# A change to a kernel

A Trainium2 kernel in raw Bass. Each change is traced through the code before it is run; then its result is given, and at the end why.

## The inputs

From the reference program:

~~~python
D_MODEL = 1024
BATCH = 1
SEQ = 256
DEPTH = 1
HEAD_DIM = 64
BLOCK_Q = 128
N_SB_HEADS = 4
DIL_PATTERNS = ((128, 1), (512, 4), (2048, 16))
N_DIL_GROUPS = len(DIL_PATTERNS)
N_DIL_HEADS = 4
N_FOX_HEADS = 4
N_DIFF_HEADS = 4
DIFF_QK_DIM = HEAD_DIM // 2
N_BRANCH = 4
BRANCH_WIDTH = 4 * HEAD_DIM
D_FF = 4 * D_MODEL
RMS_EPS = 1e-6
N_ALIBI = N_DIL_GROUPS * N_DIL_HEADS + N_DIFF_HEADS
SB_W = N_SB_HEADS * HEAD_DIM
DIL_W = N_DIL_GROUPS * N_DIL_HEADS * HEAD_DIM
FOX_W = N_FOX_HEADS * HEAD_DIM
DIFF_QK_W = N_DIFF_HEADS * 2 * DIFF_QK_DIM
DIFF_V_W = N_DIFF_HEADS * HEAD_DIM
GATE_W = N_BRANCH * D_MODEL
SPLIT_SIZES = (SB_W,) * 3 + (DIL_W,) * 3 + (FOX_W,) * 3 + (N_FOX_HEADS,) + (DIFF_QK_W, DIFF_QK_W, DIFF_V_W) + (GATE_W,)
D_IN = sum(SPLIT_SIZES)
SPLIT_OFFSETS = tuple(sum(SPLIT_SIZES[:i + 1]) for i in range(len(SPLIT_SIZES) - 1))
D_MIX = D_MODEL
ATTN_WIDTH = D_MIX // 2
CONV_WIDTH = D_MIX - ATTN_WIDTH
N_HEADS = 8
CONV_KERNEL = 31
MOBA_BLOCK = 256
def setup_inputs(seed=0):
    out = dict(first_inputs(seed))
    for name, value in second_inputs(seed + 1).items():
        if name != "x":
            out[name + "_2"] = value
    return out
def setup_inputs(seed=0):
    import zlib
    import numpy as np
    out = dict(_drawn_inputs(seed))
    spreads = {}
    factors = {'lambda_k1': 2.991,
     'lambda_q2': 5.798,
     'lambda_k2': 5.549,
     'norm1_g_2': 5.032,
     'glu_b_2': 5.659,
     'q_norm_g_2': 8.0,
     'k_norm_g_2': 8.0,
     'dw_b_2': 10.284,
     'conv_ln_g_2': 18.052,
     'conv_ln_b_2': 20.333,
     'norm2_g_2': 3.906}
    for name, (base, spread) in spreads.items():
        noise = np.random.default_rng([zlib.crc32(name.encode()), seed]).standard_normal(out[name].shape)
        drawn = base * np.exp(spread * noise) if base else spread * noise
        out[name] = __import__('jax').numpy.asarray(drawn.astype(out[name].dtype))
    for name, factor in factors.items():
        out[name] = (out[name] * factor).astype(out[name].dtype)
    return out
~~~

## The kernel

This version passes the check below. Parts that the changes do not touch are left out, as marked.

~~~python
import concourse.bass as bass
from concourse import mybir
from contextlib import ExitStack
F32 = mybir.dt.float32
F32R = mybir.dt.float32r
ALU = mybir.AluOpType
ACT = mybir.ActivationFunctionType
AX = mybir.AxisListType
D = 1024
S = 256
EPS = 1e-6
DFF1 = 4096
DFF2 = 2816
NRAW = 4
NSPL = 4
NPC = 4
NEG = -1e30
SLOPES = [2.0 ** (-8.0 * i / 16) for i in range(1, 17)]
SL_DIL = [SLOPES[0:4], SLOPES[8:12], SLOPES[12:16]]
SL_DIFF = SLOPES[4:8]
PAR = {}
CST = {}
def _layout():
    n = 0
    for name, w in (("g_mlp", 8), ("g_fin", 8), ("g_n1", 8), ("g_n2", 8), ("glu_b", 8),
                    ("dw_w", 124), ("dw_b", 4), ("ln_g", 4), ("ln_b", 4), ("b_f", 4), ("lam", 128),
                    ("g_diff", 64), ("dwb_ph", 4)):
        PAR[name] = (n, w)
        n += w
    PAR["_n"] = n
    n = 0
    for name, w in (("ident", 128), ("g_mix", 8), ("maskF", 256)):
        CST[name] = (n, w)
        n += w
    CST["_n0"] = n
    n = 0
    for name, w in (("DD", 1536), ("MB", 384), ("UO", 256), ("LG", 128)):
        CST[name] = (n, w)
        n += w
    CST["_n1"] = n
_layout()
CH1 = [(0, 512), (512, 512), (1024, 512), (1536, 512), (2048, 512), (2560, 512), (3072, 512),
       (3584, 260), (3844, 512), (4356, 256)] + [(4612 + 512 * i, 512) for i in range(8)]
PAIRS = {0: [(0, "qk", 0, 0.125), (256, "qk", 2, 1.0)],
         1: [(0, "v", 0, None), (256, "qk", 4, 0.125)],
         2: [(0, "qk", 6, 0.125), (256, "qk", 8, 0.125)],
         3: [(0, "qk", 12, 1.0), (256, "qk", 14, 1.0)],
         4: [(0, "qk", 10, 1.0), (256, "v", 256, None)],
         5: [(0, "v", 512, None), (256, "v", 768, None)],
         6: [(0, "qk", 16, 0.125), (256, "qk", 18, 1.0)],
         7: [(0, "v", 1024, None)],
         8: [(0, "qk", 20, 32 ** -0.5), (256, "qk", 22, 1.0)],
         9: [(0, "v", 1280, None)]}
CLS = (2, 3, 5)
QP = [(c, col, dst, sc) for c in range(10) for col, kind, dst, sc in PAIRS[c] if kind == "qk"]
VP = {6: (13, 14, 15, 16), 8: (17, 18, 19, 20), 10: (21, 22, 22, 23), 16: (29, 30, 31, 32),
      18: (33, 34, 35, 36), 20: (41, 42, 43, 44), 22: (45, 46, 47, 48)}
CH2 = [(2048, 512), (1536, 512), (0, 512), (512, 512), (1024, 512)]
HC2 = [4, 4, 4, 4, 4, 2]
W_ACC = {(0, 0): 3, (1, 0): 4, (0, 1): 7, (1, 1): 0}
# ... lines 61 to 135 left out
    def wait_ge(self, sem, v):
        if v > self.had.get(sem.num, 0):
            self.e.wait_ge(sem, v)
            self.had[sem.num] = v
# ... lines 140 to 142 left out
def build(nc, ctx, x_d, xt_d, w_in, w_br, w_out, w_up, w_dn, w_in2, w_out2, w_g2, w_u2, w_gu, w_d2, par_d, par2_d, cst_d, tw_d, out_d):
    def sb(name, shape, dt=F32, c=ctx):
        return c.enter_context(nc.sbuf_tensor(name, shape, dt))
# ... lines 146 to 159 left out
    with ExitStack() as r1:
        qk2T = sb("qk2T", [128, 12, S], c=r1)
    with ExitStack() as r2:
        Bhi = sb("Bhi", [128, 8, S], F32R, c=r2)
        Blo = sb("Blo", [128, 8, S], F32R, c=r2)
        gap = ExitStack()
        with ExitStack() as r5:
            LGr = sb("LGr", [128, 128], F32R, c=r5)
        gates = sb("gates", [128, 2, 4096], c=gap)
        r1 = ExitStack()
        qkB = sb("qkB", [128, 8, S], c=r1)
        V = sb("V", [128, 2, 1536], c=r1)
        Sb = sb("Sb", [128, 2, 768], c=r1)
        with ExitStack() as r5:
            LH = sb("LH", [128, 2, 768], F32R, c=r5)
        PT = sb("PT", [128, 2, 768], c=r1)
        cs1 = sb("cs1", [128, N1], c=r1)
        nlf = sb("nlf", [128, 2, 128], c=r1)
        r1.close()
        r3 = ExitStack()
        r4 = ExitStack()
        hhi = sb("hhi", [128, 2, 4, S], F32R, c=r4)
        hlo = sb("hlo", [128, 2, 4, S], F32R, c=r4)
        hT = sb("hT", [128, 2, 4, S], c=r4)
        r4.close()
        tw = sb("tw", [128, 3, 2048], c=r3)
        ust = sb("ust", [128, 2, 2, 512], c=r3)
        V2 = sb("V2", [128, 2, 512], c=r3)
        tg = sb("tg", [128, 2, 512], c=r3)
        rope = sb("rope", [128, 2, 256], c=r3)
# ... lines 190 to 196 stand in the diff
        PT2 = sb("PT2", [128, 2, 512], c=g2)
        S2 = sb("S2", [128, 3, 384], c=g2)
        odd = sb("odd", [128, 2, 144], c=g2)
        g2.close()
    b = [ctx.enter_context(nc.psum_tensor(f"b{i}", [128, 512], F32)) for i in range(3)]
    SS = ctx.enter_context(nc.psum_tensor("SS", [128, 1024], F32))
    TT = ctx.enter_context(nc.psum_tensor("TT", [128, 1024], F32))
    OO = ctx.enter_context(nc.psum_tensor("OO", [128, 512], F32))
    bank = {0: b[0][:], 1: b[1][:], 2: b[2][:], 3: SS[:, 0:512], 4: SS[:, 512:1024],
            5: TT[:, 0:512], 6: TT[:, 512:1024], 7: OO[:]}
    def sem(name):
        return ctx.enter_context(nc.semaphore(name))
    d_raw = [sem(f"d_raw{i}") for i in range(NRAW)]
    d_piece = [sem(f"d_piece{i}") for i in range(4 * NPC)]
    d_xt = [sem(f"d_xt{i}") for i in range(5)]
    d_cs0, d_gain = sem("d_cs0"), sem("d_gain")
    d_x0, d_x1, d_par, d_cst, d_cs1, d_par2, d_tw, d_tw3, d_hp, d_out = [
        sem(n) for n in ("d_x0", "d_x1", "d_par", "d_cst", "d_cs1", "d_par2", "d_tw", "d_tw3", "d_hp",
                         "d_out")]
    s_mm, s_xt, s_tp = sem("s_mm"), sem("s_xt"), sem("s_tp")
    s_sz, s_sc, s_spv = sem("s_sb_scores"), sem("s_sb_sums"), sem("s_sb_pv")
    s_z, s_t, s_o, s_fc = sem("s_scores"), sem("s_pturn"), sem("s_pv"), sem("s_fsum")
    s_ut, s_rt, s_cp = sem("s_uturn"), sem("s_rturn"), sem("s_convpe")
    s_az, s_at, s_ap, s_l1, s_l2 = sem("s_a_scores"), sem("s_a_turn"), sem("s_a_pv"), sem("s_ln1"), sem("s_ln2")
    s_hi, s_xh, s_ev, s_sq = sem("s_whi"), sem("s_xhi"), sem("s_evac"), sem("s_squares")
    s_lx, s_tpa, s_sl, s_sx = sem("s_lamexp"), sem("s_pair_act"), sem("s_sb_ln"), sem("s_sb_exp")
    s_e, s_pc, s_fl, s_sig, s_up = sem("s_exp"), sem("s_pcopy"), sem("s_fln"), sem("s_sigmoid"), sem("s_relu2")
    s_gs, s_rq, s_q2, s_ae, s_ac = sem("s_glusig"), sem("s_rsq"), sem("s_qk2"), sem("s_a_exp"), sem("s_a_copy")
    s_aw, s_ln, s_sg, s_u2 = sem("s_a_write"), sem("s_lnsilu"), sem("s_silu"), sem("s_gateup")
    s_ph = sem("s_phases")
# ... lines 227 to 235 left out
    s_ug, s_rv, s_am, s_al, s_ca, s_cf, s_lv = [
# ... lines 237 to 246 left out
    def pcol(name, i=0, n=1):
        o, w = PAR[name]
        return par[:, o + i:o + i + n]
    ident = cst[:, 0:128]
# ... lines 251 to 348 left out
    XG = {key: i for i, key in enumerate(k for k in X if k[0] in ("N1", "N2", "N3"))}
    RS = {key: i for i, key in enumerate(["r1", "d0", "d1", "r2", "r3", "r4", "q0", "q1", "q2", "q3", "l0", "l1", "r5"])}
    SQ = {key: i for i, key in enumerate([("x", t) for t in range(2)] + [("N1", t, n) for t, n in ORD]
                                         + [("N2", t, n) for t, n in ORD]
                                         + [("N3", t, n) for t, n in ORD])}
    def sum_split(h):
        return LH[:, h % 2, 0:384], LH[:, h % 2, 384:768]
    nsq = nlf[:].rearrange("p t x -> p (t x)")
    mhalf = stat(16)
    ss1, r1v = stat(2), stat(2)
    roots = stat(4)
    r1_, r1q = roots[:, 0:4:2], roots[:, 1:4:2]
    r1d = stat(2)
    VS = PT[:, :, 512:768]
    lamt, lame, lam, nlam, lscr = stat(2), stat(2), stat(1), stat(1), stat(64)
    ff, lf, cumq, e1 = stat(8), stat(8), stat(8), stat(8)
    stat_l = [stat(1) for _ in range(8)]
    stat_m = [stat(2) for _ in range(8)]
    stat_s = [stat(2) for _ in range(8)]
    lc = [stat(1) for _ in range(8)]
    rs4, rv4, rr4 = [stat(4) for _ in range(2)], [stat(4) for _ in range(2)], [stat(4) for _ in range(2)]
    o2, o3, o4, o5 = stat(4), stat(4), stat(4), stat(4)
    smx = {k: (stat(2), stat(2), stat(2)) for k in ("r2", "r3", "r4", "r5")}
    r2_, r3_, r5_ = smx["r2"][2], smx["r3"][2], smx["r5"][2]
    r3s, r4_ = stat(2), stat(2)
    gg = stat(8)
    rqn = [stat(8) for _ in range(2)]
    rp8, rpv, rpr = [stat(8) for _ in range(4)], [stat(8) for _ in range(4)], [stat(8) for _ in range(4)]
    bs, mv, lnv, lnr = [[stat(n) for _ in range(2)] for n in (6, 2, 1, 1)]
    r1c, r1cq = rpv[3][:, 0:4:2], rpv[3][:, 1:4:2]
# ... lines 379 to 385 stand in the diff
    BG1, BG2 = timetable1(), timetable2()
    x_v = x_d.rearrange("(t p) d -> p t d", p=128)
    xt_v = xt_d.rearrange("(k p) s -> p k s", p=128)
    xT = ys[:].rearrange("p t d -> p (t d)").rearrange("p (k s) -> p k s", k=8)
    XP = [(0, 1), (1, 2), (2, 4), (4, 6), (6, 8)]
    XIN = {k: i for i, (a, z_) in enumerate(XP) for k in range(a, z_)}
    o_v = out_d.rearrange("(t p) d -> p t d", p=128)
    qB4 = qkB[:].rearrange("p (r a) q -> p r a q", r=2)
    KTILE = {2: 8, 10: 4, 12: 6, 14: 10, 18: 8, 22: 4}
    def qk_parts(dst):
        if dst in KTILE:
            return [(slice(0, 128), qkA[:, KTILE[dst]:KTILE[dst] + 2, :])]
        if dst == 20:
            return [(slice(32 * b, 32 * b + 32), qB4[32 * b:32 * b + 32, :, b, :]) for b in range(4)]
        if dst == 4:
            return [(slice(64 * b, 64 * b + 64), qB4[64 * b:64 * b + 64, :, 2 * b, :]) for b in range(2)]
        return [(slice(64 * b, 64 * b + 64), qkA[64 * b:64 * b + 64, 2 * b:2 * b + 2, :]) for b in range(2)]
    def dil_cols(qb):
        m = 128 * (qb + 1)
        return [(0, m), (m, m // 2), (m + m // 2, m // 2)]
    def fox_k(h):
        return qkA[:, 8 + h // 2 if h % 2 else 6 + 4 * (h // 2), :]
    def pair_done(dst):
        if dst in VP:
            return s_vt, list(VP).index(dst) + 1
        side = [q[2] for q in QP if q[2] not in VP and (q[2] // 2) % 2 == (dst // 2) % 2]
        return (s_tpd, s_tpa)[(dst // 2) % 2], side.index(dst) + 1
    TP = {i: n for n, i in enumerate(i for i, q in enumerate(QP) if q[2] not in VP)}
    def read_out(c):
        mine = [i for i, q in enumerate(QP) if q[0] <= c]
# ... lines 416 to 452 left out
    def _(e):
# ... lines 454 to 489 left out
        for i in range(NRAW, nu):
# ... lines 491 to 496 left out
            if i == at:
# ... lines 498 to 500 left out
                e.dma_start(par2[:], par2_d).then_inc(d_par2, 16)
            if i == unit_of["p2", 3, 0, 0]:
                w.wait_ge(s_mm, done("dn", 7, 1, 1))
                for q in range(3):
                    e.dma_start(tw[:, q, :], tw_d[:, 2048 * q:2048 * q + 2048]).then_inc(d_tw, 16)
            if i == unit_of["wo2", 0, 1, 0]:
                w.wait_ge(s_ph, 2)
                for k in range(2):
                    e.dma_start(hp[64:128, 2 * k, 0:143], odd[0:64, k, 0:143]).then_inc(d_hp, 16)
                    e.dma_start(hp[0:64, 2 * k + 1, 0:143], odd[64:128, k, 0:143]).then_inc(d_hp, 16)
# ... lines 511 to 516 left out
    def _(e):
        w = Gate(e)
        gone = {}
        def clear(bk):
            if bk in gone:
                w.wait_ge(*gone[bk])
        def turn4(dst, src, n=4, parity=False):
            for k in range(n):
# ... lines 525 to 527 left out
                ins = e.transpose(d, src[:, 128 * k:128 * k + 128], ident)
            return ins
        def turn_x(key, src, n=4, parity=False):
# ... lines 531 to 533 left out
            gone[bk] = (s_xg, XG[key] + 1) if key in XG else (s_xl, X[key] + 1)
# ... lines 535 to 563 left out
        def first_chunk():
# ... lines 565 to 583 left out
            gone[3], gone[4] = (s_ev, 1), (s_ev, 2)
        w.wait_ge(s_warm, 1)
        for i in range(8):
            e.matmul(bank[7], Blo[:, 0, 0:128], Blo[:, 0:1, 0:128].broadcast_to([128, 4, 128]), start=True, stop=True)
# ... lines 588 to 597 left out
        def tp(i):
            c, col, dst, sc = QP[i]
            bk = 5 + (dst // 2) % 2
            w.wait_ge(s_ev, 2 * c + 2)
            clear(bk)
            a = 1024 + 512 * (c % 6) + col
            if c == 3:
                turned = by_head(col // 256)
                for h in range(4):
                    ins = e.transpose(bank[bk][:, 128 * h:128 * h + 128], turned[:, 128 * h:128 * h + 128], ident)
            for j in range(2 if c != 3 else 0):
                for t in range(2):
                    ins = e.transpose(bank[bk][:, 256 * j + 128 * t:256 * j + 128 * t + 128],
                                      gates[:, t, a + 128 * j:a + 128 * j + 128], ident)
            ins.then_inc(s_tp, 1)
            gone[bk] = pair_done(dst)
        def sz(h):
# ... lines 615 to 622 left out
            gone[bk] = (s_sm, h + 1)
        def sc(h, s):
# ... lines 625 to 636 left out
            gone[bk] = (s_su, h + 1)
        def sp(h):
            bk = obank["sb", h] = next_o()
            w.wait_ge(s_ev, 4)
# ... lines 641 to 648 left out
            gone[bk] = (s_so, h + 1)
        def z(n):
# ... lines 651 to 654 left out
            if kind == "dil":
# ... lines 656 to 664 left out
                gone[bk] = (s_zf, n + 1)
# ... lines 666 to 683 left out
            gone[bk] = (s_zf, n + 1)
        def pt(n, s):
# ... lines 686 to 693 left out
            gone[bk] = (s_pc, n + 1)
        def pv(n):
# ... lines 696 to 698 left out
            if kind == "dil":
                wide = 128
                w.wait_ge(s_ev, 12)
                w.wait_ge(s_vs, 1)
                vs = [V[:, kb, 256 + 64 * h:320 + 64 * h].unsqueeze(1).broadcast_to([128, 2, 64]) for kb in range(kn)]
                vs += [V[:, :, 256 + 256 * g + 64 * h:320 + 256 * g + 64 * h] for g in (1, 2)] if qb else \
                    [VS[:, :, 64 * h:64 * h + 64]]
            else:
                w.wait_ge(s_ev, 16 if kind == "fox" else 20)
# ... lines 708 to 716 left out
            gone[bk] = (s_w, n + 1)
        def fc():
# ... lines 719 to 728 left out
            gone[bk] = (s_fq, 1)
# ... lines 730 to 762 left out
        for c in range(1, 18):
            for q, (ui, t) in enumerate(order1(c)):
                if ui == 0 and c > 1:
                    w.wait_ge(s_ev, 2 * (c - 1) + t + 1)
# ... lines 767 to 770 left out
        gone[0], gone[1] = (s_ev, 35), (s_ev, 36)
        for hf in range(2):
            for n in range(4):
                for t in range(2):
# ... lines 775 to 780 left out
                    gone[bk] = (s_mix, 2 * hf + t + 1) if n == 3 else (s_gm, g + 1)
# ... lines 782 to 799 left out
        for k, (t, n) in enumerate(ORD):
# ... lines 801 to 803 left out
            gone[bk] = (s_res, k + 1)
# ... lines 805 to 816 left out
        def down(name, j, key, last, tail=None):
            hi, lo = hhi[:, j % 2], hlo[:, j % 2]
            for k, (n, t) in enumerate(PLAIN):
# ... lines 820 to 824 left out
                if last:
                    gone[bk] = (s_res, 4 + k + 1)
                if tail:
                    tail(k)
        for j in range(8):
            def turn_h(j=j):
                for t in range(2):
                    w.wait_ge(s_up, 2 * j + t + 1)
                    turn_x(("H", j, t), ust[:, j % 2, t, :])
            if j == 0:
                up("up", 0, "N1", Bhi, Blo, lambda q: turn_res("N1", 1, 1) if q == 0 else None)
            else:
                up("up", j, "N1", Bhi, Blo, (lambda q: last_h() if q == 1 else None) if j == 1 else None)
            last_h = turn_h
            gone[1], gone[2] = (s_up, 2 * j + 1), (s_up, 2 * j + 2)
            if j:
                down("dn", j - 1, "H", False, (lambda k: turn_h() if k == 2 else None) if j == 7 else None)
        down("dn", 7, "H", True, lambda k: k and turn_res("N2", *ORD[k - 1]))
        def ut(i, c):
            bk = tbank["u", c, i] = next_t()
            w.wait_ge(s_ev, 36 + (2 if c == 0 else 0) + i + 1)
            clear(bk)
            turn4(bank[bk], ys[:, i, 512 * c:512 * c + 512]).then_inc(s_ut, 1)
            gone[bk] = (s_gs, i + 1) if c else (s_ug, i + 1)
        def rturn(i):
            w.wait_ge(s_ra, i + 1)
            clear(5 + i % 2)
            turn4(bank[5 + i % 2], rope_buf(i)[0]).then_inc(s_rt, 1)
            gone[5 + i % 2] = (s_q2, i + 1)
        def conv(m):
            i = m // 4
            if m == 0:
                w.wait_ge(s_ph, 2)
                w.wait_ge(d_hp, 64)
                w.wait_ge(d_tw, 48)
                clear(7)
# ... lines 861 to 871 stand in the diff
            clear(bk)
            Z, q, k = bank[bk], qk2T[:, 4 * (h % 2) + h // 2, :], qk2T[:, 8 + h // 2, :]
            e.matmul(Z[:, 0:128], q[:, 0:128], k[:, 0:128], start=True, stop=True)
            e.matmul(Z[:, 128:384], q[:, 128:256], k, start=True, stop=True).then_inc(s_az, 1)
            gone[bk] = (s_am, h + 1)
        def at(h):
            bk = tbank["a", h] = next_t()
            w.wait_ge(s_ae, h + 1)
            clear(bk)
            turn4(bank[bk], S2[:, h % 3, :], 3).then_inc(s_at, 1)
            gone[bk] = (s_ac, h + 1)
        def ap(h):
            w.wait_ge(s_ev, 36 + 10)
            w.wait_ge(s_ac, h + 1)
            bk = h % 2
            clear(bk)
            P, v = PT2[:, h % 2, :], V2[:, :, 64 * h:64 * h + 64]
            e.matmul(bank[bk][:, 0:64], P[:, 0:128], v[:, 0, :], start=True, stop=True)
            e.matmul(bank[bk][:, 64:128], P[:, 128:256], v[:, 0, :], start=True, stop=False)
            e.matmul(bank[bk][:, 64:128], P[:, 256:384], v[:, 1, :], start=False, stop=True).then_inc(s_ap, 1)
            gone[bk] = (s_aw, h + 1)
        def stages2(s):
            for name, i in BG2[s]:
                if name == "gt":
                    ut(i, 1)
                elif name == "ut":
                    ut(i, 0)
                elif name == "r2":
                    rturn(i)
        for i in range(5):
            for q, (ui, t) in enumerate(PLAIN):
# ... lines 903 to 907 left out
                gone[bk] = (s_ev, 36 + 2 * i + t + 1)
                if i == 0 and q == 0:
                    turn_res("N2", 1, 1)
                stages2(4 * i + q)
        n_conv = [0]
        def tile_part():
            conv(n_conv[0])
            n_conv[0] += 1
        for k in range(8):
            if k:
                az(k)
                tile_part()
                at(k - 1)
            else:
                tile_part()
                az(k)
            if k < 4:
                tile_part()
            if k > 1:
                ap(k - 2)
        tile_part()
        ap(6)
        at(7)
        tile_part()
        ap(7)
        tile_part()
        for t in range(2):
            key = ("Y", t, 0)
            xbank[key] = next_t()
            w.wait_ge(s_aw, 8)
            turn_x(key, ys[:, t, 0:512])
        tile_part()
        def ln_turn(p):
            bk = NBK[p]
# ... lines 942 to 953 stand in the diff
            turn4(bank[NBK[p]], ys[:, p, 512:1024]).then_inc(s_l2, 1)
            gone[NBK[p]] = (s_ln, 2)
        def ln_backs():
            ln_back(0)
            ln_back(1)
        for n in range(2):
            for t in range(2):
                bk = W_ACC[t, n]
                w.wait_ge(s_xl, X["Y", t, 0] + 1)
                clear(bk)
                product(("wo2", 0, n, t), Bhi, Blo, 0, t, lambda c0, bk=bk: bank[bk], True, False,
                        between=ln_backs if (n, t) == (1, 0) else None)
                if (n, t) == (0, 0):
                    ln_turn(0)
                    ln_turn(1)
        for k, (t, n) in enumerate(ORD):
            bk = W_ACC[t, n]
            product(("wo2", 1, n, t), Bhi, Blo, 4, t, lambda c0, bk=bk: bank[bk], False, True,
                    at={0: (s_xl, X["Y", t, 1] + 1), 2: (s_xl, X["Y", t, 2] + 1)})
            gone[bk] = (s_res, 8 + k + 1)
            if k:
                turn_res("N3", *ORD[k - 1])
        for j in range(6):
            nk = HC2[j]
            if j == 0:
                up("g", 0, "N3", Ahi, Alo, lambda q: turn_res("N3", 1, 1) if q == 0 else None)
            else:
                up("g", j, "N3", Ahi, Alo)
            if j < 5:
                gone[1], gone[2] = (s_sg, 2 * j + 1), (s_sg, 2 * j + 2)
                up("u", j, None, Ahi, Alo)
            gone[1], gone[2] = (s_u2, 2 * j + 1), (s_u2, 2 * j + 2)
# ... lines 986 to 995 left out
    def _(e):
# ... lines 997 to 1047 left out
        def evac(c, t):
# ... lines 1049 to 1055 left out
            if c >= 10:
# ... lines 1057 to 1060 left out
                e.mul(o, bank[t], r).then_inc(s_ev, 1)
# ... lines 1062 to 1080 left out
            ins.then_inc(s_ev, 1)
# ... lines 1082 to 1127 left out
        def vs():
            k = s_ev, 2 * 5 + 2
# ... lines 1130 to 1178 left out
        def sigmoid(m):
            o = 1024 * (m % 4) + 512 * (m // 4)
            k = 2 * (m % 4) + m // 4
            w.wait_ge(s_ev, 2 * (10 + k) + 2)
# ... lines 1183 to 1245 left out
        for j in range(8):
            for q, (ui, t) in enumerate(PLAIN):
# ... lines 1248 to 1253 left out
                if j == 3 and q == 0:
                    w.wait_ge(d_par2, 16)
                    e.activation(g2row, par2[:, 0:1024], ACT.Square).then_inc(s_g2, 1)
# ... lines 1257 to 1275 left out
        def evac2(i, t):
# ... lines 1277 to 1285 left out
            e.mul(o, bank[P2B[i % 2][t]], r).then_inc(s_ev, 1)
        def gs(t):
            w.wait_ge(s_ut, t + 1)
            for k in range(4):
                ins = e.activation(ca[:, k, 128 * t:128 * t + 128], bank[tbank["u", 1, t]][:, 128 * k:128 * k + 128],
                                   ACT.Sigmoid, bias=pcol("glu_b", 4 + k))
            ins.then_inc(s_gs, 1)
        def ph(t):
# ... lines 1294 to 1296 left out
            for k in range(2):
                u = tg[:, t, 128 * k:128 * k + 128].rearrange("p (u r) -> p r u", r=2)
                for i, p in ((2 * k, 0), (2 * k + 1, 64)):
                    e.copy(hp[p:p + 64, i, u0:u0 + 64], u[p:p + 64, 0, :])
                ins = e.copy(odd[:, k, u0:u0 + 64], u[:, 1, :])
            ins.then_inc(s_ph, 1)
        def r0(i):
            w.wait_ge(s_ev, 36 + 4 + i + 1)
# ... lines 1305 to 1328 left out
        def aw(h):
# ... lines 1330 to 1333 left out
            e.mul(ys[:, 1, 64 * h:64 * h + 64], bank[h % 2][:, 64:128], stat_s[h][:, 1:2]).then_inc(s_aw, 1)
# ... lines 1335 to 1357 left out
        for k in range(10):
            if k < 8:
                am(k)
            if k == 4:
                w.wait_ge(s_cp, 1)
                e.dma_start(tw[:, 0, :], tw_d[:, 3 * 2048:4 * 2048]).then_inc(d_tw3, 16)
# ... lines 1364 to 1369 left out
        def ln_silu():
            e.preload_act_table_set("silu_and_others")
            w.wait_ge(s_l2, 2)
            for q in range(2):
                for k in (2 * q, 2 * q + 1):
                    for p in range(2):
                        ins = e.activation(co[:, k, :].rearrange("p (u r) -> p r u", r=2)[:, p, :],
                                           bank[NBK[p]][:, 128 * k:128 * k + 128], ACT.Silu, bias=pcol("ln_b", k),
                                           scale=pcol("ln_g", k))
# ... lines 1379 to 1422 left out
    def _(e):
# ... lines 1424 to 1452 left out
        def x_gain(key, col, dst):
# ... lines 1454 to 1456 left out
            e.tensor_tensor(dst, ps, col.unsqueeze(2).broadcast_to([128, 4, 128]), ALU.mult).then_inc(s_xg, 1)
        def variance(key, v, src, count):
            e.tensor_scalar(v, src, 1.0 / count, EPS, ALU.mult, ALU.add).then_inc(s_var, 1)
# ... lines 1460 to 1481 left out
        e.tensor_reduce(lamt, lscr.rearrange("p (a b) -> p a b", a=2), AX.X, ALU.add).then_inc(s_lam, 1)
# ... lines 1483 to 1485 left out
        e.tensor_tensor(gg, pcol("g_fin", 0, 8), pcol("g_n1", 0, 8), ALU.mult)
        k_nlam = []
        def lambda_end():
# ... lines 1489 to 1491 left out
            k_nlam.append(own(e.tensor_scalar(nlam, lam, -1.0, -0.2, ALU.mult, ALU.add)))
        def flogit(t):
            w.wait_ge(s_ev, 2 * 7 + t + 1)
            w.wait_ge(s_rs, RS["r1"] + 1)
            e.scalar_tensor_tensor(out=ff[:, 4 * t:4 * t + 4], in0=bank[t][:, 256:260], scalar=r1_[:, t:t + 1],
                                   in1=pcol("b_f", 0, 4), op0=ALU.mult, op1=ALU.add).then_inc(s_f, 1)
# ... lines 1498 to 1510 left out
        def vt(i, m):
            c, col, dst, sc = QP[i]
            w.wait_ge(s_ev, 2 * c + 2)
# ... lines 1514 to 1522 left out
            row = slice(32 * m, 32 * m + 32)
            if c in CLS:
                b = m // 2
                heads = gates[:, b, a:a + 256].rearrange("p (h f x) -> p h f x", h=4, f=2)[:, :, m % 2, :]
                tile = qkB[row, 1:8:2, :] if dst == 6 else qkA[row, 12:16, :]
# ... lines 1528 to 1533 left out
            if dst == 18 and m < 2:
                tile = qkA[row, 6:11:4, :]
            elif dst in KTILE:
                tile = qkA[row, KTILE[dst]:KTILE[dst] + 2, :]
            elif dst == 20:
                tile = qB4[row, :, m, :]
            else:
                o = 2 * (m // 2)
                tile = qkA[row, o:o + 2, :]
# ... lines 1543 to 1547 left out
        def sm(h):
# ... lines 1549 to 1551 left out
            e.tensor_tensor(Sb[:, h % 2, 0:384], bank[zbank["sb", h]][:, 0:384], c1("MB"), ALU.add).then_inc(s_sm, 1)
        def ss(h):
            zm, L = Sb[:, h % 2, 0:384], Sb[:, h % 2, 384:768]
            w.wait_ge(s_sl, h + 1)
            e.scalar_tensor_tensor(out=L, in0=zm, scalar=0.0, in1=L, op0=ALU.max, op1=ALU.add).then_inc(s_ss, 1)
# ... lines 1557 to 1563 left out
            e.tensor_tensor(zm, zm, bank[tbank["sb", h]][:, 0:384], ALU.subtract).then_inc(s_su, 1)
# ... lines 1565 to 1567 left out
                ins = e.tensor_copy(ys[:, qb, 64 * h:64 * h + 64], bank[obank["sb", h]][:, 64 * qb:64 * qb + 64])
            ins.then_inc(s_so, 1)
        def z(n):
# ... lines 1571 to 1579 left out
            if kind == "dil":
                P = Sb[:, n % 2, 0:2 * m]
                for g, (o, mg) in enumerate(dil_cols(qb)):
                    ins = e.scalar_tensor_tensor(
                        out=P[:, o:o + mg], in0=c1("DD", 384 * g + off, mg), scalar=-SL_DIL[g][h],
                        in1=bank[zbank[n]][:, o:o + mg], op0=ALU.mult, op1=ALU.add)
            elif kind == "fox":
                w.wait_ge(s_fq, 1)
                P = Sb[:, n % 2, 0:m]
                ins = e.scalar_tensor_tensor(
                    out=P, in0=bank[zbank[n]][:, 0:m], scalar=cumq[:, 4 * qb + h:4 * qb + h + 1],
                    in1=maskF[:, 256 - m:256], op0=ALU.add, op1=ALU.add)
            else:
                P = Sb[:, n % 2, 0:2 * m]
                for c in range(2):
                    ins = e.scalar_tensor_tensor(
                        out=P[:, m * c:m * c + m], in0=c1("DD", 1152 + off, m), scalar=-SL_DIFF[h],
                        in1=bank[zbank[n]][:, m * c:m * c + m], op0=ALU.mult, op1=ALU.add)
# ... lines 1598 to 1603 left out
        def cb(n):
# ... lines 1605 to 1612 left out
            e.scalar_tensor_tensor(out=P[:, 0:m], in0=P[:, m:2 * m], scalar=co, in1=P[:, 0:m], op0=ALU.mult,
                                   op1=ALU.add).then_inc(s_cb, 1)
# ... lines 1615 to 1649 left out
        def dn(t):
# ... lines 1651 to 1654 left out
            k = own(e.tensor_reduce(rs4[t], nsq.rearrange("p (h d) -> p h d", h=4), AX.X, ALU.add))
            w.wait_ge(s_dve, k)
            variance(f"d{t}", rv4[t], rs4[t], 64)
        def de(t):
            y3 = ys[:, t, 768:1024].rearrange("p (h d) -> p h d", h=4)
            w.wait_ge(s_rs, RS[f"d{t}"] + 1)
            k = own(e.tensor_tensor(y3, y3, rr4[t].unsqueeze(2).broadcast_to([128, 4, 64]), ALU.mult))
            w.wait_ge(s_dve, k)
            e.scalar_tensor_tensor(out=y3, in0=y3, scalar=0.8,
                                   in1=pcol("g_diff", 0, 64).unsqueeze(1).broadcast_to([128, 4, 64]),
# ... lines 1665 to 1709 left out
        def gated(hf, n, t):
# ... lines 1711 to 1726 left out
            e.tensor_tensor(mx, mx, bk, ALU.add).then_inc(s_mix, 1)
# ... lines 1728 to 1737 left out
        def residual(base, t, n):
            xs = xr[:, t, 512 * n:512 * n + 512]
            if base == 8:
                e.scalar_tensor_tensor(out=xs, in0=xs, scalar=r3_[:, t:t + 1], in1=bank[W_ACC[t, n]], op0=ALU.mult,
                                       op1=ALU.add).then_inc(s_res, 1)
                return
            e.tensor_tensor(xs, xs, bank[W_ACC[t, n]], ALU.add).then_inc(s_res, 1)
# ... lines 1745 to 1752 left out
        def out_proj(name, norm, base, gain):
# ... lines 1754 to 1767 left out
            for k, (t, n) in enumerate(ORD):
                w.wait_ge(s_mm, done(name, 1, n, t))
                residual(base, t, n)
                if k:
                    p = ORD[k - 1]
                    gained((norm, *p), pcol(gain, 4 * p[1], 4), lambda: before(name, 1, n, t))
# ... lines 1774 to 1776 left out
        def stats(key, o, sq):
# ... lines 1778 to 1780 left out
            k = own(e.tensor_tensor(sm_, o2v[:, :, 0], o2v[:, :, 1], ALU.add))
            w.wait_ge(s_dve, k)
            variance(key, v, sm_, D)
        def tables():
            w.wait_ge(d_par2, 16)
            for qk in range(2):
                g = par2[:, 1024 + 64 * qk:1088 + 64 * qk]
                for t in range(2):
                    o = (qk * 2 + t) * 64
                    e.tensor_tensor(RT[:, o:o + 64], par2[:, 1152 + 64 * t:1216 + 64 * t], g, ALU.mult)
                    e.tensor_tensor(RT2[:, o:o + 32], par2[:, 1280 + 64 * t:1312 + 64 * t], g[:, 32:64], ALU.mult)
                    ins = e.tensor_tensor(RT2[:, o + 32:o + 64], par2[:, 1312 + 64 * t:1344 + 64 * t], g[:, 0:32],
# ... lines 1793 to 1810 left out
        for j in range(8):
            for q, (ui, t) in enumerate(PLAIN):
# ... lines 1813 to 1817 left out
                if j == 0 and q == 0:
                    gained(("N1", 1, 1), pcol("g_mlp", 4, 4))
# ... lines 1820 to 1839 left out
        def square_sum(t, n):
# ... lines 1841 to 1843 left out
            return own(e.tensor_tensor_reduce(sq, sq, g2row[:, 512 * n:512 * n + 512], 1.0, 0.0, ALU.mult, ALU.add,
                                              o4[:, 2 * t + n:2 * t + n + 1]))
        def stats2():
# ... lines 1847 to 1853 left out
            e.tensor_tensor(sm_, o4v[:, :, 0], o4v[:, :, 1], ALU.add)
# ... lines 1855 to 1862 left out
        def r0(i):
            w.wait_ge(s_rq, i + 1)
            k = own(e.tensor_reduce(rp8[i], tg[:, i % 2, :].rearrange("p (h d) -> p h d", h=8), AX.X, ALU.add))
# ... lines 1866 to 1868 left out
        def ra(i):
# ... lines 1870 to 1874 left out
            cA = RT[:, of:of + 64].unsqueeze(1).broadcast_to([128, 8, 64])
            sA = RT2[:, of:of + 32].unsqueeze(1).broadcast_to([128, 8, 32])
            sB = RT2[:, of + 32:of + 64].unsqueeze(1).broadcast_to([128, 8, 32])
            w.wait_ge(s_ev, 36 + 4 + i + 1)
# ... lines 1879 to 1884 left out
            if qk:
                k_ra[i] = own(e.tensor_tensor(w1, w1, w2, ALU.add))
            else:
                e.tensor_tensor(w1, w1, w2, ALU.add).then_inc(s_ra, 1)
        k_rn = [0, 0]
        def r1(i):
# ... lines 1891 to 1897 left out
            e.tensor_tensor(w13, w13, rpr[i].unsqueeze(2).broadcast_to([128, 8, 64]), ALU.mult).then_inc(s_ra, 1)
        def ug(t):
# ... lines 1900 to 1903 left out
            for k in range(2):
                e.scalar_tensor_tensor(
                    out=ch[:, k, 30 + 128 * t:158 + 128 * t], in0=src[:, 128 * k:128 * k + 128],
                    scalar=pcol("glu_b", k), in1=ca[:, k, 128 * t:128 * t + 128], op0=ALU.add, op1=ALU.mult)
            for k in range(2, 4):
                ins = e.scalar_tensor_tensor(
                    out=tg[:, t, 128 * k - 256:128 * k - 128], in0=src[:, 128 * k:128 * k + 128],
                    scalar=pcol("glu_b", k), in1=ca[:, k, 128 * t:128 * t + 128], op0=ALU.add, op1=ALU.mult)
# ... lines 1912 to 1914 left out
        def conv(n):
            for i in range(n_tap[0], min(n_tap[0] + n, 62)):
                j, k = i // 2, i % 2
                x = ch[:, k, j:j + 256]
                tap = pcol("dw_w", 31 * k + j)
                w.wait_ge(s_dve, k_tap[k])
                if j == 0:
                    w.wait_ge(s_ug, 2)
                    k_tap[k] = own(e.tensor_scalar(ca[:, k, :], x, tap, pcol("dw_b", k), ALU.mult, ALU.add))
                elif j < 30:
                    k_tap[k] = own(e.scalar_tensor_tensor(out=ca[:, k, :], in0=x, scalar=tap, in1=ca[:, k, :],
                                                          op0=ALU.mult, op1=ALU.add))
                else:
                    ev = lambda a: a.rearrange("p (u r) -> p r u", r=2)
                    e.scalar_tensor_tensor(out=cdv[:, k, :].rearrange("p (r u) -> p r u", r=2), in0=ev(x), scalar=tap,
                                           in1=ev(ca[:, k, :]), op0=ALU.mult, op1=ALU.add).then_inc(s_ca, 1)
            n_tap[0] += n
        def am(h):
# ... lines 1933 to 1937 left out
            e.tensor_tensor_reduce(P[:, 0:128], Z[:, 0:128], maskF[:, 128:256], rqn[0][:, h:h + 1], 3e38, ALU.add, ALU.min,
                                   nm[:, 0:1])
            e.tensor_tensor_reduce(P[:, 128:384], Z[:, 128:384], maskF, rqn[1][:, h:h + 1], 3e38, ALU.add, ALU.min,
# ... lines 1941 to 1945 left out
            for name, i in BG2[s]:
                if name == "ra":
                    ra(i)
                elif name == "cv":
                    conv(i)
        for i in range(5):
            for q, (ui, t) in enumerate(PLAIN):
                for name, h in BG2[4 * i + q]:
                    if name == "r1":
                        r1(h)
                    elif name == "r0":
                        r0(h)
                if i == 0 and q == 0:
                    before("p2", 0, ui, t)
                    square_sum(0, 0)
                    square_sum(1, 0)
                    turn2(1, 1)
                    stats2()
                before("p2", i, ui, t)
                stages2(4 * i + q)
                for name, h in BG2[4 * i + q]:
                    if name == "ug":
                        ug(h)
        before("wo2", 0, 0, 0)
        for k in range(10):
            if k < 8:
                am(k)
            if 1 <= k < 9:
                at(k - 1)
            conv((6, 6, 6, 6, 4, 4, 4, 4, 8, 0)[k])
# ... lines 1976 to 1983 stand in the diff
                k = own(e.bn_stats(bs[p], bank[NBK[p]]))
                w.wait_ge(s_dve, k)
                k = own(e.bn_aggr(mv[p], bs[p]))
                w.wait_ge(s_dve, k)
                variance(f"l{p}", lnv[p], mv[p][:, 1:2], 1)
            for p in range(2):
                w.wait_ge(s_rs, RS[f"l{p}"] + 1)
                e.tensor_scalar(ys[:, p, 512:1024], bank[NBK[p]], mv[p][:, 0:1], lnr[p], ALU.subtract,
                                ALU.mult).then_inc(s_lv, 1)
        w.wait_ge(s_pg, 4)
        out_proj("wo2", "N3", 8, "g_n2")
        def gate_up(j, t):
            n = 128 * HC2[j]
            src = bank[1 + t][:, 0:512] if j < 5 else bank[1 + t][:, 256:512]
            w.wait_ge(s_mm, done("u" if j < 5 else "g", j, 1, t))
            w.wait_ge(s_sg, 2 * j + t + 1)
            w.wait_ge(s_rs, RS["r5"] + 1)
            if j >= 2:
                w.wait_ge(*turned(("G", j - 2, t)))
            e.scalar_tensor_tensor(out=ust[:, j % 2, t, 0:n], in0=src, scalar=r5_[:, t:t + 1],
                                   in1=ys[:, t, 0:n], op0=ALU.mult, op1=ALU.mult).then_inc(s_u2, 1)
        def gated_lo(j):
            for t in range(2):
                if j >= 2:
                    w.wait_ge(s_mm, done("d2", j - 2, 1, 1))
                x_lo(("G", j, t), turned_half(("G", j, t)) if ("G", j) in HV else None)
        for j in range(6):
            for q, (ui, t) in enumerate(PLAIN):
                before("g", j, ui, t)
                if j == 1:
                    turn_part(("G", 0), q, (s_u2, 2))
                if j > 1 and q == 0:
# ... lines 2016 to 2018 left out
                if j == 0 and q == 0:
                    gained(("N3", 1, 1), pcol("g_n2", 4, 4))
# ... lines 2021 to 2043 left out
        for t in range(2):
            for n in range(2):
                if (t, n) == (1, 1):
# ... lines 2047 to 2050 left out
                    e.tensor_tensor(xr[:, 1, 768:1024], xr[:, 1, 768:1024], bank[2][:, 0:256],
                                    ALU.add).then_inc(s_res, 1)
# ... lines 2053 to 2056 left out
    def _(e):
# ... lines 2058 to 2078 left out
        for hf in range(2):
            for n in (1, 2):
                for t in range(2):
# ... lines 2082 to 2086 left out
                    e.tensor_tensor(mx, mx, sg, ALU.add).then_inc(s_pm, 1)
        root("r2", r2_, smx["r2"][1], 2)
        w.wait_ge(s_mix, 4)
        e.memset(ch[:, :, 0:30], 0.0)
        e.memset(odd[:, :, 0:15], 0.0)
        e.memset(hp[:, :, 0:15], 0.0).then_inc(s_pad, 1)
# ... lines 2093 to 2099 left out
        for t, n in ORD:
            xs = xr[:, t, 512 * n:512 * n + 512]
            e.tensor_tensor(xs, xs, par2[:, 512 * n:512 * n + 512], ALU.mult).then_inc(s_pg, 1)
# ... lines 2103 to 2107 left out
def _row_order():
    import numpy as np
    return np.arange(S).reshape(2, 64, 2).transpose(0, 2, 1).reshape(S)
def _constants():
    import numpy as np
    q = np.arange(128)
    pair = _row_order().reshape(2, 2, 64)
    ident = np.eye(128, dtype=np.float32)
    tri = np.where(q[None, :] <= q[:, None], 0.0, NEG).astype(np.float32)
    maskF = np.concatenate([np.zeros((128, 128), np.float32), tri], axis=1)
    DDs = []
    for window, dil in ((128, 1), (512, 4), (2048, 16), (10 ** 9, 1)):
        blocks = []
        if dil > 1:
            table = np.zeros((128, 384), np.float32)
            for t in range(2):
                for b in range(2):
                    keys = pair[0:t + 1, b].reshape(-1)
                    dist = pair[t, b][:, None] - keys[None, :]
                    ok = (dist >= 0) & (dist % dil == 0) & (dist <= window)
                    table[64 * b:64 * b + 64, 128 * t:128 * t + keys.size] = np.where(ok, dist, 1e30)
            DDs.append(table)
            continue
        rows = _row_order()[0:128] if window == 128 else q
        for qo, ko in ((0, 0), (128, 0), (128, 128)):
            dist = (rows[:, None] + qo) - (q[None, :] + ko)
            ok = (dist >= 0) & (dist % dil == 0) & (dist <= window)
            blocks.append(np.where(ok, dist, 1e30).astype(np.float32))
        DDs.append(np.concatenate(blocks, axis=1))
    kk, qq = q[:, None], q[None, :]
    strict = np.where(kk < qq, 0.0, NEG).astype(np.float32)
    MB = np.concatenate([strict, np.zeros((128, 128), np.float32), strict], axis=1)
    UO = np.concatenate([(kk <= qq).astype(np.float32), np.ones((128, 128), np.float32)], axis=1)
    LG = (kk >= qq).astype(np.float32)
    return ident, np.concatenate([maskF] + DDs + [MB, UO, LG], axis=1).astype(np.float32)
def _rope():
    import numpy as np
    pos = np.arange(256, dtype=np.float32)
    inv = np.power(np.float32(10000.0), -np.arange(0, 64, 2, dtype=np.float32) / np.float32(64)).astype(np.float32)
    ang = (pos[:, None] * inv[None, :]).astype(np.float32)
    cos, sin = np.cos(ang).astype(np.float32), np.sin(ang).astype(np.float32)
    c = np.concatenate([cos, cos], axis=1)
    s = np.concatenate([-sin, sin], axis=1)
    lay = lambda a: a.reshape(2, 128, 64).transpose(1, 0, 2).reshape(128, 128)
    return lay(c), lay(s)
def _phases(v):
    import numpy as np
    c = v[:, 256:].reshape(-1, 4, 64)
    return np.concatenate([c, c], axis=2).transpose(0, 2, 1)
def _shifts(dw):
    import numpy as np
    c = dw[:, 256:].reshape(31, 4, 64)
    m = np.zeros((2, 64, 4, 16, 2, 64), np.float32)
    ch = np.arange(64)
    for i in range(4):
        for s in range(16):
# ... lines 2164 to 2171 stand in the diff
    import concourse.bacc as bacc
    from concourse.bass_utils import run_bass_kernel_spmd
    a = {k: np.asarray(v) for k, v in inputs.items()}
    col = lambda v, n: v.reshape(n, 128).T
    row = lambda v: np.broadcast_to(v.reshape(1, -1), (128, v.size))
    dw = a["dw_w_2"][0].reshape(31, 4, 128).transpose(2, 1, 0).reshape(128, 124)
    par = np.concatenate([
        col(a["mlp_norm_g"], 8), col(a["final_norm_g"], 8), col(a["norm1_g_2"], 8),
        col(a["norm2_g_2"], 8), col(a["glu_b_2"], 8), dw, col(a["dw_b_2"], 4), col(a["conv_ln_g_2"], 4),
        col(a["conv_ln_b_2"], 4), row(a["b_forget"]), row(a["lambda_q1"]), row(a["lambda_q2"]),
# ... lines 2182 to 2188 stand in the diff
    arrays = {
        "x": a["x"][0], "xt": a["x"][0].T, "w_in": w_in, "w_br": a["w_branch"][0].reshape(1024, 1024), "w_out": a["w_out"][0],
        "w_up": a["w_up"][0], "w_dn": a["w_down"][0], "w_in2": a["w_in_2"][0], "w_out2": a["w_out_2"][0],
        "w_g2": a["w_gate_2"][0], "w_u2": a["w_up_2"][0],
        "w_gu": np.concatenate([a["w_gate_2"][0][:, 2560:], a["w_up_2"][0][:, 2560:]], axis=1),
        "w_d2": a["w_down_2"][0],
        "par": par, "par2": par2, "cst": np.concatenate([ident, col(a["mix_norm_g"], 8), tables], axis=1), "tw": _shifts(a["dw_w_2"][0]),
    }
    nc = bacc.Bacc("TRN2", target_bir_lowering=False, num_devices=1, dynamic_dma_scratch_size=1024)
    args, ins = [], {}
    for name, v in arrays.items():
        v = np.ascontiguousarray(v)
        ins["in_" + name] = v
        args.append(nc.dram_tensor("in_" + name, v.shape, mybir.dt.from_np(v.dtype), kind="ExternalInput").ap())
    args.append(nc.dram_tensor("out_0", (S, D), F32, kind="ExternalOutput").ap())
    program(nc, *args)
    r = run_bass_kernel_spmd(nc, [ins], core_ids=[0])
    return r.results[0]["out_0"].reshape(1, S, D)
~~~

## The check

Each version is built for the chip and then run in the instruction-level simulator with its race detector on. The run must end, and the outputs must be finite and agree with the reference within bounds. A version can fail by a data race, a semaphore race, a deadlock, NaN or inf, wrong values, a read of memory that it has not written, or a refusal by the build. The simulator fills memory that was never written with NaN and refuses most reads of bytes that still belong to an earlier tile.

## Change 1, to the kernel above

~~~diff
--- before.py
+++ after.py
@@ -190,7 +190,7 @@
         r3.close()
         gap.close()
         g2 = ExitStack()
-        par2 = sb("par2", [128, 1024 + 128 + 256], c=g2)
+        par2 = sb("par2", [128, 1024 + 128 + 256 + 256], c=g2)
         ch = sb("ch", [128, 2, 288], c=g2)
         hp = sb("hp", [128, 4, 144], c=g2)
         ca = sb("ca", [128, 4, S], c=g2)
@@ -379,7 +379,7 @@
     RT, RT2 = rope[:, 0, :], rope[:, 1, :]
     g2row = PT2[:].rearrange("p a b -> p (a b)")
     NT, NSH = 4, 16
-    cph = ca[:, 2:4, :].rearrange("p k t -> p (k t)").rearrange("p (i u) -> p i u", i=NT)
+    dwb_row = par2[:, 1408:1664]
     cdv = ust[:, 1, 0, :].rearrange("p (k t) -> p k t", k=2)
     co = ust[:, 0, :, :].rearrange("p a b -> p (a b)").rearrange("p (k t) -> p k t", k=4)
     NBK = {0: 1, 1: 2}
@@ -861,11 +861,11 @@
             if m == 12:
                 w.wait_ge(d_tw3, 16)
             for j in range(4 * (m % 4), 4 * (m % 4) + 4):
-                ins = e.matmul(bank[7][:, 128 * i:128 * i + 128], tw[:, i % 3, 128 * j:128 * j + 128],
-                               hp[:, i, j:j + 128], start=j == 0, stop=j == NSH - 1)
+                ins = e.matmul(bank[7][:, 128 * i:128 * i + 128], hp[:, i, j:j + 128],
+                               tw[:, i % 3, 128 * j:128 * j + 128], start=j == 0, stop=j == NSH - 1)
             if m % 4 == 3:
                 ins.then_inc(s_cp, 1)
-                gone[7] = (s_cf, 1)
+                gone[7] = (s_cf, 2)
         def az(h):
             bk = zbank["a", h] = 3 + h % 2
             w.wait_ge(s_q2, 4)
@@ -942,12 +942,7 @@
             clear(bk)
             w.wait_ge(s_ca, 2)
             for k in range(2):
-                e.transpose(bank[bk][:, 128 * k:128 * k + 128], cdv[:, k, 128 * p:128 * p + 128], ident)
-            w.wait_ge(s_cf, 1)
-            for i in range(NT):
-                q = 64 * (p ^ (i % 2))
-                ins = e.matmul(bank[bk][:, 256 + 64 * i:320 + 64 * i], cph[:, i, :], ident[:, q:q + 64],
-                               start=True, stop=True)
+                ins = e.transpose(bank[bk][:, 128 * k:128 * k + 128], cdv[:, k, 128 * p:128 * p + 128], ident)
             ins.then_inc(s_l1, 1)
         def ln_back(p):
             w.wait_ge(s_lv, p + 1)
@@ -1976,11 +1971,16 @@
         x_lo(("Y", 0, 0))
         x_lo(("Y", 1, 0))
         w.wait_ge(s_cp, NT)
-        e.tensor_tensor(cph, bank[7].rearrange("p (i u) -> p i u", i=NT),
-                        pcol("dwb_ph", 0, NT).unsqueeze(2).broadcast_to([128, NT, 128]), ALU.add).then_inc(s_cf, 1)
+        w.wait_ge(s_aw, 8)
+        w.wait_ge(s_ev, 36 + 10)
+        taps = bank[7].rearrange("p (i r c) -> p r i c", i=NT, r=2)
+        for p in range(2):
+            e.tensor_tensor(bank[NBK[p]][:, 256:512].rearrange("p (i c) -> p i c", i=NT), taps[:, p],
+                            dwb_row.rearrange("p (i c) -> p i c", i=NT), ALU.add).then_inc(s_cf, 1)
         def ln():
             for p in range(2):
                 w.wait_ge(s_l1, p + 1)
+                w.wait_ge(s_cf, p + 1)
                 k = own(e.bn_stats(bs[p], bank[NBK[p]]))
                 w.wait_ge(s_dve, k)
                 k = own(e.bn_aggr(mv[p], bs[p]))
@@ -2164,8 +2164,7 @@
             for r in range(2):
                 for p in range(2):
                     if 0 <= 2 * s + r - p <= 30:
-                        a, b = (r, p) if i % 2 == 0 else (1 - r, 1 - p)
-                        m[a, ch, i, s, b, ch] = c[2 * s + r - p, i]
+                        m[r if i % 2 == 0 else 1 - r, ch, i, s, p, ch] = c[2 * s + r - p, i]
     return m.reshape(128, 4 * 16 * 128)
 def kernel(**inputs):
     import numpy as np
@@ -2182,7 +2181,8 @@
         row(a["lambda_k1"]), row(a["lambda_k2"]), row(a["diff_norm_g"]),
         _phases(a["dw_b_2"][0, None])[0]], axis=1)
     cosT, sinT = _rope()
-    par2 = np.concatenate([row(a["final_norm_g"]), row(a["q_norm_g_2"]), row(a["k_norm_g_2"]), cosT, sinT], axis=1)
+    par2 = np.concatenate([row(a["final_norm_g"]), row(a["q_norm_g_2"]), row(a["k_norm_g_2"]), cosT, sinT,
+                           row(a["dw_b_2"][0, 256:])], axis=1)
     ident, tables = _constants()
     w_in = a["w_in"][0].copy()
     w_in[:, 1536:2304] = np.roll(a["w_in"][0][:, 1536:2304], -256, axis=1)
~~~

### Trace

1. The hunks in order.
- `par2` grows by 256 fp32 columns, to [128, 1664].
- `cph` (view of `ca[:, 2:4, :]`) goes; `dwb_row = par2[:, 1408:1664]` comes.
- PE `conv(m)`: stationary and moving operands swapped, output still bank 7; `gone[7]` becomes `(s_cf, 2)`.
- PE `ln_turn(p)`: the `s_cf` wait and four matmuls into `bank[bk][:, 256:512]` go; `s_l1` moves to the last transpose into columns 0:256.
- VectorE: new waits `s_aw >= 8`, `s_ev >= 46`; two `tensor_tensor` adds read bank 7 and `dwb_row`, write `bank[NBK[p]][:, 256:512]` (banks 1, 2), each incrementing `s_cf`; `ln` also waits `s_cf >= p + 1`.
- Host `_shifts`: the column parity index becomes `p` for every `i`.
- Host `par2`: `row(dw_b_2[0, 256:])` appended.

2. `par2` layout and space. Widths 1024 + 64 + 64 + 128 + 128 = 1408, plus 256 = 1664, so `dwb_row` covers exactly the new columns, and `e.dma_start(par2[:], par2_d)` writes them. VectorE waits `d_par2 >= 16` in `tables()`, printed earlier in its program. Growth is 1 KiB per partition. `ch`, `hp`, `ca`, `PT2`, `S2`, `odd` shift up by 1 KiB inside the `g2` stack; the sizes of the neighbouring tensors are left out, so neither the total nor the aliasing can be formed.

3. The swapped matmul. A matmul computes stationary transposed times moving. Now stationary is `hp[:, i, j:j + 128]`, [128 (parity, channel), 128 u], and moving is the `tw` slice, [128, 128 (p, channel)]. The output is [128 u, 128 (p, channel)]. For m = 0, i = 0, j = 0..3, `start` at j = 0; m = 7, i = 1, j = 12..15, `stop` at 15; m = 15, i = 3, `tw[:, 0]` after `d_tw3`, columns 384:512. The highest `hp` column is 15 + 127 = 142, as before. Groups are sequential: each `start` clears the bank's written bits only after the preceding group finished, and the data stay. Both operands are fp32 SBUF with 128 partitions.

4. Values. `m` has axes (row parity, ch, i, s, column parity, ch). Before, odd `i` had column parity `1 - p`, undone by `q = 64 * (p ^ (i % 2))`. Now column parity is `p` throughout; the row parity `1 - r` for odd `i` stays, matching `hp[p:p + 64, i]` with `(2 * k + 1, 64)`. `taps` splits bank 7's 512 columns as (i, r, c) = 4 × 2 × 64, so `taps[:, p]` is [128 u, 4, 64] for parity p. The old matmul gave `cph[:, i, :].T @ ident[:, q:q + 64]`, a [128 u, 64] block at columns 256 + 64i. The new write puts the same block there. Bias: `_phases` used channel 256 + 64i + c; `dwb_row` index 64i + c is that channel. The arithmetic agrees.

5. Operand legality of the new adds. One PSUM tensor input (bank 7), one SBUF input, an fp32 PSUM output. The Trainium skill, "PSUM — Partial Sum Buffer", allows VectorE one tensor input from PSUM and 4-byte writes. Legal.

6. Prior users of banks 1 and 2. `ap(h)` uses bank `h % 2`; ScalarE `aw` reads it and increments `s_aw`; `s_aw >= 8` covers h = 7 on bank 1. `s_ev >= 46` covers the ten `evac2` reads. Both counts are the ones PE already waits on in `ap` and before the `Y` turns. Bank 7 is complete at `s_cp >= 4`. Those earlier accesses are ordered before the adds.

7. The removed block in `ln_turn` took one wait with it: `w.wait_ge(s_cf, 1)`. What remains printed is `clear(bk)`, `w.wait_ge(s_ca, 2)`, two transposes into `bank[bk][:, 0:256]`. Question: is any transpose ordered against VectorE's write to columns 256:512 of the same bank?
- `clear(1)`: `gone[1]` is `(s_aw, 8)` from `ap(7)`. `clear(2)`: last set as an `s_ev` count in the `p2` loop. Neither names `s_cf`.
- `s_ca >= 2` comes from the last two taps of VectorE `conv`; the counts sum to 6·4 + 4·4 + 8 = 48 in the k-loop plus the `cv` stages, all printed before the adds.
- The preceding product `("wo2", 0, 0, 0)` waits `s_xl >= X["Y", 0, 0] + 1`, raised by `x_lo(("Y", 0, 0))`, also before the adds.
So no PE wait before `ln_turn` lies after the adds in VectorE's order.

8. The other direction. The adds wait `s_cp >= 4`, `s_aw >= 8`, `s_ev >= 46`. The last `conv(15)` is the final `tile_part()`, before the `wo2` loop, so none of these follows `ln_turn`. `s_l1` is waited only inside `ln()`, after the adds. `clear(bk)` for `W_ACC[0, 0] = 3` names `s_am`, not `s_cf`; `clear(7)` with `(s_cf, 2)` comes at (n, t) = (1, 0), after both `ln_turn` calls. Nothing orders the PE transposes into banks 1 and 2 against the VectorE writes into those banks. The waits inside `product` are left out. VectorE reaches the adds after `x_lo(("Y", 1, 0))`, while PE runs one product after `x_lo(("Y", 0, 0))` and then transposes, so real overlap is plausible.

9. Do disjoint columns save it? The Trainium skill, "PSUM — Partial Sum Buffer", states that two different engines on one bank and quadrant collide even at disjoint columns, and that guarding must go by bank, not address. Both accesses span all 128 partitions, so all four quadrants are shared. This is an unordered PE write and VectorE write on bank 1, and again on bank 2: a PSUM bank conflict.

10. Remaining places. `bn_stats(bank[NBK[p]])` waits `s_l1 >= p + 1` and `s_cf >= p + 1`, so both halves are written before the read. `s_cf` reaches 2, which `gone[7]` needs; the adds depend only on PE work before the `wo2` loop, so no cycle forms. `s_cf` is incremented only by VectorE in order, so 1 and 2 are each met by one increment. `ln_back` waits `s_lv`, after the adds. The transposes' bit clearing touches no data in columns 256:512.

11. Weighing. Values, shapes, legality and counts hold. The one fault is steps 7 to 9: the dropped `s_cf` wait leaves PE transposes and the new VectorE writes unordered within banks 1 and 2. A pass would need the detector to judge by bytes only, or a wait in the left-out lines to order them. The forecast is a data race by PSUM bank conflict.

Verdict before the run: it fails with a data race (chance of passing: 36 in 100).

### Result

The version failed with a data race.

~~~text
PsumBankConflict: PSUM bank conflict (core 0): PE WRITE(b1) and the earlier DVE WRITE(b1) both use PSUM bank 1, partitions 0-31, and nothing orders them: the earlier instruction is DVE instruction #767 and engine PE is only synchronized with DVE instructions through #765.
Prior Instruction I-6748 : DVE TensorTensor wait:S[s_evac]>=46 out=[dt.float32@b1_set+256:[[512, 128], [1, 256]]] in=[dt.float32@OO_set:[[512, 128], [128, 4], [1, 64]], dt.float32@par2_set+1408:[[1664, 128], [1, 256]]] op=AluOpType.add  update:S[s_convfin]++1
Current Instruction I-3432 :  PE Matmult wait:S[s_convdve]>=2 out=[dt.float32@b1_set:[[512, 128], [1, 128]]] in=[dt.float32@cst_set:[[392, 128], [1, 128]], dt.float32@ust_set+1024:[[2048, 128], [1, 128]]] start_tensor_calc=True stop_tensor_calc=True is_transpose=True tile_size=(128, 128) tile_position=(0, 0) 
~~~

## Trying a fix

Step 7 found this fault. The PE transpose in `ln_turn(0)` writes b1 after only `s_convdve>=2`; DVE #767, which increments `s_convfin` (`s_cf`), is past #765. Bank 2 repeats it. `ln_turn(p)` needs `s_cf >= p + 1`.

~~~diff
--- before.py
+++ after.py
@@ -942,4 +942,5 @@
             clear(bk)
             w.wait_ge(s_ca, 2)
+            w.wait_ge(s_cf, p + 1)
             for k in range(2):
                 ins = e.transpose(bank[bk][:, 128 * k:128 * k + 128], cdv[:, k, 128 * p:128 * p + 128], ident)
~~~

Each pair of transposes now follows the add into its own bank. The adds wait only for PE and ScalarE work from before the `wo2` loop, so no cycle appears. The second `s_cf` increment follows the counted first, so the wait for 1 is safe. The `g2` tensors total 25,216 bytes per partition, inside the 32,768 of `gates`. A hidden fault in left-out lines or in the reference comparison remains possible, but a pass is likely. Chance of passing: 90 in 100.

The patched version passed the check.

The run confirms that the patched version is free of reported races and agrees with the reference within bounds; it was not run on a chip. The patch cures the fault. It fixes the order as add first, so the transposes and the PE instructions behind them wait for the add. The bank rule forbids the overlap of a bank's transposes with its add in any case. The `s_cf` wait in `ln` now looks redundant, since `s_l1` follows it.

## Why change 1 failed

The Trainium skill, "PSUM — Partial Sum Buffer", gives the rule: two engines that use one bank and quadrant must be ordered even at disjoint columns. Before the change the VectorE add wrote `cph` in SBUF, so PE alone wrote banks 1 and 2 until `s_l1`.

A chip would be harmed whenever the two accesses overlap (not run): by that page, status 1004 and mostly dropped VectorE writes.

The trace in hindsight. Steps 7 to 9 decided it. Step 11 is false in "the dropped `s_cf` wait leaves PE transposes and the new VectorE writes unordered": the old `w.wait_ge(s_cf, 1)` stood after the transposes, so keeping it there would not have ordered `ln_turn(0)`; the new PSUM write is the cause. Step 2 is false in saying that the sizes are left out: the `g2` tensors are all printed in the kernel and the diff, they now total 25,216 bytes per partition, and they lie in the space that `gates` held.

Step 7 rested on left-out lines for `gone[2]` and for `x_lo` raising `s_xl`, step 8 for `product`. The message settles that no PE wait before the first bank 1 transpose reaches the add; `clear(2)` comes after that transpose, so `gone[2]` stays unsettled. The message also settles step 11's doubt: the check goes by bank. Bank 2 is not reported; `p + 1` covers it in the patched version, whose pass also bears out step 4's values in the simulator.

To carry over. When a change moves an engine's read or write into a PSUM bank, look for waits that order it, one way or the other, against every access by another engine to the same bank and quadrant, even at disjoint columns. A wait placed at the later reader does not order the writers.
